# A change to a kernel

A Trainium2 kernel in raw Bass. Each change is traced through the code before it is run; then its result is given, and at the end why.

## The inputs

From the reference program:

~~~python
D_MODEL = 1024
BATCH = 1
SEQ = 256
DEPTH = 1
N_FOX_HEADS = 8
FOX_HEAD_DIM = 64
FOX_WIDTH = N_FOX_HEADS * FOX_HEAD_DIM
N_DIFF_HEADS = 4
DIFF_QK_DIM = 64
DIFF_V_DIM = 2 * DIFF_QK_DIM
DIFF_QK_WIDTH = N_DIFF_HEADS * 2 * DIFF_QK_DIM
DIFF_WIDTH = N_DIFF_HEADS * DIFF_V_DIM
MIX_WIDTH = FOX_WIDTH + DIFF_WIDTH
IN_SIZES = (FOX_WIDTH, FOX_WIDTH, FOX_WIDTH, N_FOX_HEADS,
            DIFF_QK_WIDTH, DIFF_QK_WIDTH, DIFF_WIDTH)
IN_WIDTH = sum(IN_SIZES)
IN_SPLITS = tuple(int(v) for v in np.cumsum(IN_SIZES)[:-1])
ROPE_THETA = 500000.0
ROPE_DIM = DIFF_QK_DIM // 4
D_FF = 2816
FFN_RESIDUAL_WEIGHT = 0.5
Q_BLOCK = 128
RMS_EPS = 1e-6
HG_HEADS = 8
HG_DK = 128
HG_DV = 128
HG_WIDTH = HG_HEADS * HG_DK
HG_CHUNK = 64
AT_HEADS = 8
AT_DH = 128
AT_WIDTH = AT_HEADS * AT_DH
MOBA_BLOCK = 256
MOBA_TOPK = 3
Q_CHUNK = 16
REL_BUCKETS = 32
REL_MAX_DIST = 128
D_FF_2 = -(-8 * D_MODEL // (3 * 256)) * 256
N_BRANCH = 2
NORM_EPS = 1e-6
IN_COLS = sum(IN_SIZES_2)
def setup_inputs(seed=0):
    out = dict(first_inputs(seed))
    for name, value in second_inputs(seed + 1).items():
        if name != "x":
            out[name + "_2"] = value
    return out
def setup_inputs(seed=0):
    import zlib
    import numpy as np
    out = dict(_drawn_inputs(seed))
    spreads = {}
    factors = {'ffn1_post_g': 3.858,
     'mix_post_g': 3.547,
     'fox_forget_b': 8.0,
     'diff_lambda_q1': 8.0,
     'diff_subln_g': 4.626,
     'ffn2_pre_g': 5.476,
     'ffn2_post_g': 7.928,
     'attn_norm_g_2': 5.625,
     'hg_out_norm_g_2': 8.0,
     'q_norm_g_2': 8.0,
     'k_norm_g_2': 8.0,
     'rel_bias_table_2': 5.003,
     'ffn_norm_g_2': 5.363}
    for name, (base, spread) in spreads.items():
        noise = np.random.default_rng([zlib.crc32(name.encode()), seed]).standard_normal(out[name].shape)
        drawn = base * np.exp(spread * noise) if base else spread * noise
        out[name] = __import__('jax').numpy.asarray(drawn.astype(out[name].dtype))
    for name, factor in factors.items():
        out[name] = (out[name] * factor).astype(out[name].dtype)
    return out
~~~

## The kernel

This version passes the check below. Parts that the changes do not touch are left out, as marked.

~~~python
from contextlib import ExitStack
import numpy as np
import concourse.bass as bass
from concourse import mybir
F32 = mybir.dt.float32
F32R = mybir.dt.float32r
BF16 = mybir.dt.bfloat16
U8 = mybir.dt.uint8
ALU = mybir.AluOpType
ACT = mybir.ActivationFunctionType
AX = mybir.AxisListType.X
P = 128
S = 256
TT = S // P
# ... lines 15 to 19 left out
BLK = 512
# ... lines 21 to 67 left out
G_TURN, G_QG, G_KG, G_GAM, G_END = 0, 72, 73, 74, 90
# ... lines 69 to 92 left out
def per(ap, m):
    n = ap.shape[1]
    return ap.rearrange("p (k o) -> p k o", o=1).to_broadcast([ap.shape[0], n, m])
def build(nc, x_d, wg_d, wu_d, wd_d, win_d, wout_d, win2_d, whg_d, wat_d, wout2_d,
          fixed_d, rows_d, post_d, rel_d, level_d, hot_d, out_d, row_d, skew_d):
    with ExitStack() as ctx:
        def sb(name, shape, dt=F32):
            return ctx.enter_context(nc.sbuf_tensor(name, shape, dt))
        def sem(name):
            return ctx.enter_context(nc.semaphore(name))
        level = sb("level", [P, N_RADIX, QN], U8)
        id16 = sb("id16", [P, P], BF16)
# ... lines 105 to 113 left out
        tmp = sb("tmp", [P, 2, BLK])
# ... lines 115 to 134 left out
        mask16 = sb("mask16", [P, P], BF16)
# ... lines 136 to 149 left out
        rden = sb("rden", [P, 12])
        acc = ctx.enter_context(nc.psum_tensor("acc", [P, TT, 2, BLK], F32))
        gu = ctx.enter_context(nc.psum_tensor("gu", [P, TT, BLK], F32))
        tp = ctx.enter_context(nc.psum_tensor("tp", [P, 2, BLK], F32))
        def block_banks(g):
            b = g - 6
            if b < 6:
                return [gu, acc[:, 0, :, :], acc[:, 1, :, :], acc[:, 0, :, :], tp, acc[:, 0, :, :]][g] if b < 0 else \
                    [gu, acc[:, 0, :, :], acc[:, 1, :, :]][b % 3]
            return [gu, tp][b % 2] if b < 14 else [acc[:, 0, :, :], tp][b % 2]
# ... lines 160 to 162 left out
        def heads(ap, n):
            return ap.rearrange("p (h n) -> p h n", h=n)
# ... lines 165 to 177 left out
        rstd_ready, pool_step, dve_step = sem("rstd_ready"), sem("pool_step"), sem("dve_step")
        post_gained = sem("post_gained")
        sil_ready, h_ready, hT_full = sem("sil_ready"), sem("h_ready"), sem("hT_full")
        hT_hi_ready, hT_lo_ready = sem("hT_hi_ready"), sem("hT_lo_ready")
        block_full, gate_sum, up_sum = sem("block_full"), sem("gate_sum"), sem("up_sum")
        gate_scaled, sil_scaled, rstd_turned, rstd_row = (
            sem("gate_scaled"), sem("sil_scaled"), sem("rstd_turned"), sem("rstd_row"))
        acc_bank, gu_first, x_half, post_mean = sem("acc_bank"), sem("gu_first"), sem("x_half"), sem("post_mean")
        evac_a, evac_d = sem("evac_a"), sem("evac_d")
        gate_rows, gate_copied = sem("gate_rows"), sem("gate_copied")
        gate_product, gate_abs, gate_log = sem("gate_product"), sem("gate_abs"), sem("gate_log")
        log_f_ready, decay_sum, aug_ready, aug_out, aug_in, padded = (
            sem("log_f_ready"), sem("decay_sum"), sem("aug_ready"), sem("aug_out"), sem("aug_in"), sem("padded"))
        lb_in, lb_exp, lam_in, lam_exp = sem("lb_in"), sem("lb_exp"), sem("lam_in"), sem("lam_exp")
        roped, moba_normed = sem("roped"), sem("moba_normed")
        qkT_full, qT_ready, kT_ready = sem("qkT_full"), sem("qT_ready"), sem("kT_ready")
        scores_done, logits_ready = sem("scores_done"), sem("logits_ready")
        max_found, nmax_ready, exp_done = sem("max_found"), sem("nmax_ready"), sem("exp_done")
        rden_ready, lam_scaled, other_scaled = sem("rden_ready"), sem("lam_scaled"), sem("other_scaled")
        pT_full, pT_a, pT_d, pv_done, o_out = sem("pT_full"), sem("pT_a"), sem("pT_d"), sem("pv_done"), sem("o_out")
        hg_sig, hg_turned, hg_f, hg_q0 = sem("hg_sig"), sem("hg_turned"), sem("hg_f"), sem("hg_q0")
        hg_q, hg_k, hg_tot, hg_prod, hg_copied = (
            sem("hg_q"), sem("hg_k"), sem("hg_tot"), sem("hg_prod"), sem("hg_copied"))
        hg_y, hg_y0, hg_built, hg_spread, hg_wide = (
            sem("hg_y"), sem("hg_y0"), sem("hg_built"), sem("hg_spread"), sem("hg_wide"))
        hg_cross, hg_o, hg_gate, hg_out = sem("hg_cross"), sem("hg_o"), sem("hg_gate"), sem("hg_out")
        merge_gates, merged = sem("merge_gates"), sem("merged")
        out_in, last_part = sem("out_in"), sem("last_part")
        EXTRA = {}
        for f in (N_FFN1, N_FFN2, N_FFN3):
            EXTRA[f + FFN_PIECES - 1] = 0
        for n in (N_WIN, N_FFN2, N_WIN2, N_FFN3):
            EXTRA[n], EXTRA[n + 1] = 1, 2
        extra_hi = [proj_rounded[:, 0, TOEP:TOEP + PIECE], proj_rounded[:, 0, 4096:4096 + PIECE],
                    proj_rounded[:, 1, 4096:4096 + PIECE]]
        extra_lo = [proj_rounded[:, 1, TOEP:TOEP + PIECE], proj_rounded[:, 0, 4096 + PIECE:4096 + 2 * PIECE],
                    proj_rounded[:, 1, 4096 + PIECE:4096 + 2 * PIECE]]
        def split_weights(k):
            if k in EXTRA:
                return extra_hi[EXTRA[k]], extra_lo[EXTRA[k]]
            return whi[:, k % RING, :], wlo[:, k % RING, :]
        def slot_former(k):
            former = k - RING
            while former in EXTRA:
                former -= RING
            return former
        block = ctx.enter_context(nc.Block())
        def landed(k, r):
            return 32 * (k // RING + (1 if k % RING == 2 else 0)) + 32 * r
        turned = acc[:, 1, :, :]
        def pair(p):
            return (1, 0, 2)[p // 4], p % 4
        def score_banks(p):
            return tp if p in (4, 6) else gu
        def late(p):
            return score_banks(p)[:, 0, :]
        def early(p):
            return score_banks(p)[:, 1, 0:S]
# ... lines 236 to 241 stand in the diff
        def total(m, t, b):
            return wout_banks(b)[:, t, :] if m == 1 else acc[:, t, b, :]
        def laid(p, q0):
            behind = (4, 1, 2)
            q = q0 + 2 + sum(behind) * (p % 4)
            out = []
            for n in behind:
                out.append(list(range(q, q + n)))
                q += n
            if p % 4 == 3:
                out[2] = []
            return out
        def halves(quarters):
            return [q // 2 for q in quarters if q % 2]
        def logits(p):
            return dec_sb[:, :, :] if p % 2 else tmp[:, :, 0:3 * P]
        def win_place(b, t):
            if b < 3:
                return proj[:, t, DQ + b * BLK:DQ + (b + 1) * BLK]
            if b < 5:
                return proj[:, t, (b - 3) * BLK:(b - 2) * BLK]
            return proj[:, t, FV:FV + BLK]
        fox_q, fox_k = ([heads(proj[:, t, at:at + 4 * S], 4) for at in (FOX_EVEN, FOX_ODD)] for t in range(TT))
        decay_rows = xs[0:8, 1, 0:S]
        def fill_bank(u, i):
            if u == T_WOUT:
                return (gu if i < 2 else acc[:, 1, :, :])[:, i % 2, :]
            return {T_FFN2: acc[:, 1, :, :], T_WHG: acc[:, 1, :, :], T_WAT: gu, T_WOUT2: gu}.get(u, tp)[:, i % 2, :]
        def first_bank(i, a):
            return tp[:, a // 2, a % 2 * P:(a % 2 + 1) * P] if i else acc[:, a // 2, a % 2, 0:P]
        def first_place(i, a):
            t, h = FILLS[T_FFN1][i]
            return [x[:, 4 * h + a, t * P:(t + 1) * P] for x in (act_hi, act_lo)]
        def first_gain(i, a):
            at = G_TURN + 4 * FILLS[T_FFN1][i][1] + a
            return cols[:, at:at + 1]
        def scaled_n(f):
            return f - 1
        def turned_place(u, t, h):
            if u in (T_WHG, T_WOUT2):
                return [heads(proj_rounded[:, t, col + h * BLK:col + (h + 1) * BLK], 4) for col in (HF, HG)]
            return [a[:, 4 * h:4 * h + 4, t * P:(t + 1) * P] for a in (act_hi, act_lo)]
        X_TURNS = [T_FFN1, T_WIN, T_FFN2, T_WIN2, T_FFN3]
        def last_hT(h, t):
            return h[:, 2 * t:2 * t + 2, P:2 * P]
        gate, row = tmp[:, 0, :].rearrange("p (a n) -> p a n", a=2), tmp[:, 1, 0:S]
        turned_rstd, turned_hid = acc[:, 1, 0, 0:S], acc[:, 1, 1, :].rearrange("p (a n) -> p a n", a=2)
        def turn_n(u):
            return 4 * u
        POST = 58
        norms = []
        for name in ("pre0", "post0", "pre1", "diff", "post1", "pre2", "post2", "pre3", "moba_q", "moba_k", "hg",
                     "pre4"):
            if name == "diff":
                norms += [(name, i, 2 + 2 * i, 2, 1 / 128) for i in range(4)]
            elif name in ("moba_q", "moba_k"):
                norms += [(name, t, (26 if name == "moba_q" else 42) + 8 * t, 8, 1 / 128) for t in range(TT)]
            else:
# ... lines 300 to 326 left out
        def to_block_end(r, t):
            if r == 0:
                return tmp[:, t, :]
# ... lines 330 to 338 left out
        def _(sp):
# ... lines 340 to 407 left out
            def post_gain(m):
# ... lines 409 to 412 left out
                sp.dma_start(post[:, :], post_d[m:m + 1, :].to_broadcast([P, D])).then_inc(post_in, 16)
# ... lines 414 to 437 left out
        def _(pe):
# ... lines 439 to 486 left out
            def warm_up(n):
                for _ in range(n):
                    pe.matmul(gu[:, 1, :], junk[:, 0:P], junk[:, 0:BLK], start=True, stop=True)
            def first_block():
# ... lines 491 to 502 left out
                def product(j, t, a, rests=None):
                    w_hi, w_lo = (w.rearrange("p (k n) -> p k n", k=4)[:, a, :] for w in split_weights(j))
                    hi, lo = (place[:, a, :] for place in turned_place(u, t, j))
                    pe.matmul(gu[:, t, :], hi, w_hi, start=j == 0 and a == 0, stop=False)
                    pe.matmul(gu[:, t, :], lo, w_hi, start=False, stop=False)
                    if rests is not None:
                        pe.wait_ge(*rests)
                    return pe.matmul(gu[:, t, :], hi, w_lo, start=False, stop=j == 1 and a == 3)
# ... lines 511 to 561 left out
            def ffn(f, n0, u_next):
# ... lines 563 to 569 left out
                def turn_last(t):
                    pe.wait_ge(h_ready, h0 + 2 * NC - 1 + t)
                    for a in range(2):
                        mm = pe.transpose(gu[:, t, a * P:(a + 1) * P], hid[:, t, a * P:(a + 1) * P], idn)
                    mm.then_inc(hT_full, 1)
                def turn_rstd():
                    pe.wait_ge(rstd_ready, norm_n(f"pre{2 * f}", 1))
                    for t in range(TT):
                        mm = pe.transpose(turned_rstd[:, t * P:(t + 1) * P], rstd[:, t:t + 1].to_broadcast([P, P]), idn)
                    mm.then_inc(rstd_turned, 1)
                def features(k, r, banks):
                    pe.wait_ge(lo_ready, k + 1 + 3 * r)
                    w_hi, w_lo = (w.rearrange("p (k n) -> p k n", k=KT) for w in split_weights(k))
                    for a in range(2):
                        for i in range(KT):
                            both = act_in[:, i, :, :].rearrange("p a n -> p (a n)")
                            pe.matmul(banks[:, a, :], w_hi[:, i, a * P:(a + 1) * P], both, start=i == 0, stop=False)
# ... lines 587 to 602 left out
                def last_down(k, t):
# ... lines 604 to 606 left out
                    for b in range(2):
                        if t and b and u_next is None:
                            for c in range(2):
                                at = slice(b * BLK + c * S, b * BLK + (c + 1) * S)
                                for a in range(2):
                                    mm = three(gu[:, c, 0:S], *of_last(a, t), w_hi[:, a, at], w_lo[:, a, at],
# ... lines 613 to 623 left out
                    return tuple(h[:, a, t * P:(t + 1) * P] for h in (hT_hi, hT_lo))
                def of_last(a, t):
                    return tuple(last_hT(h, t)[:, a, :] for h in (act_hi, act_lo))
                features(n0 + 2, 0, tp)
                turn_rstd()
                turn_hidden()
                features(n0 + 3, 0, gu)
                pe.wait_ge(rstd_row, f + 1)
                pe.wait_ge(hT_lo_ready, t0 + 1)
                for t in range(TT):
                    down(n0 + 4, 0, of_step, True, t)
                with pe.Fori(2, NC - 1) as c:
                    pe.wait_ge(gate_sum, s0 + 2 * (c - 1))
                    features(n0 + 5, c - 2, tp)
                    pe.wait_ge(hT_lo_ready, t0 + 2 * c - 1)
                    for t in range(TT):
                        down(n0 + 6, c - 2, of_step, False, t)
                    pe.wait_ge(up_sum, s0 + 2 * (c - 1))
                    features(n0 + 7, c - 2, gu)
                k = n0 + 3 * NC - 4
                pe.wait_ge(gate_sum, s0 + 2 * (NC - 2))
                half(k, 0, tp, 0, 0)
                half(k + 1, 0, tp, 1, 0).then_inc(gu_first, 1)
                half(k, 0, tp, 0, 1)
                half(k + 1, 0, tp, 1, 1)
                pe.wait_ge(up_sum, s0 + 2 * (NC - 2))
                turn_last(0)
                pe.wait_ge(hT_lo_ready, t0 + 2 * NC - 3)
                down(k + 2, 0, of_step, False, 0)
                turn_last(1)
                pe.wait_ge(hT_lo_ready, t0 + 2 * NC - 2)
                last_down(k + 3, 0)
                down(k + 2, 0, of_step, False, 1, ends=u_next is None)
                pe.wait_ge(hT_lo_ready, t0 + 2 * NC - 1)
                last_down(k + 3, 1)
            def turn_qk(p):
                kind, i = pair(p)
                for n in range(2):
                    for h in range(2 if kind == 2 else 1):
                        for t in range(TT):
                            col = ((FQ, FK)[n] + i * P, (DQ, DK)[n] + i * P, (AQ, AK)[n] + i * S + h * P)[kind]
                            mm = pe.transpose(turned[:, n, h * S + t * P:h * S + (t + 1) * P], proj[:, t, col:col + P], idn)
                mm.then_inc(qkT_full, 1)
            def scores(p):
                kind, i = pair(p)
                pe.wait_ge(qT_ready, p + 1)
                pe.wait_ge(kT_ready, p + 1)
                if p == 4:
                    pe.wait_ge(aug_in, 16 * 4)
                if p in (1, 2, 3, 9, 10, 11):
                    pe.wait_ge(o_out, p)
                elif p in (5, 6, 7):
                    pe.wait_ge(o_out, p - 1)
                if p == 5:
                    pe.wait_ge(turn_scaled, scaled_n(turn_n(T_WOUT) + 1))
                for h in range(2):
                    rows_used = AUG if kind == 0 and h == 0 else P
                    if kind == 0:
                        q, k = (a[h][0:rows_used, i, :] for a in (fox_q, fox_k))
# ... lines 683 to 694 stand in the diff
                for h in range(2):
                    for n in range(3):
                        mm = pe.transpose(turned[:, h, n * P:(n + 1) * P], e_sb[:, h, n * P:(n + 1) * P], idn)
                mm.then_inc(pT_full, 1)
            def values(p):
                kind, i = pair(p)
                if p >= 2:
                    pe.wait_ge(o_out, p - 1)
                for h in range(2):
                    wid = 64 if kind == 0 else P
                    col = (FV + i * P + 64 * h, DV + i * P, AV + i * S + h * P)[kind]
                    v = [proj[:, t, col:col + wid] for t in range(TT)]
                    o = [o_place(p, h, t) for t in range(TT)]
                    pe.matmul(o[1], pT_sb[:, h, 0:P], v[0], start=True, stop=False)
                    pe.matmul(o[1], pT_sb[:, h, P:2 * P], v[1], start=False, stop=True)
                    mm = pe.matmul(o[0], pT_sb[:, h, 2 * P:3 * P], v[0], start=True, stop=True)
                mm.then_inc(pv_done, 1)
            def weights_read(p):
                pe.wait_ge(pT_a, p + 1)
                pe.wait_ge(pT_d, p + 1)
            def diff_and_fox():
                left = [(h, a) for h in range(DIFF_FROM, 24) for a in range(4)]
                def behind(n):
                    for _ in range(n):
                        h, a = left.pop(0)
                        block_half(N_WIN, 0, h, tiles=[a])
                units = [(t, a) for t in range(TT) for a in range(4)]
                def products(n):
                    for _ in range(n):
                        t, a = units.pop(0)
                        filled(T_WOUT, t + 1)
                        half(N_WOUT, 0, wout_banks(0), 1, t, tiles=[a], first_j=1)
                behind(DIFF_LEAD[0])
                pe.wait_ge(evac_a, 3)
                pe.wait_ge(evac_d, 3)
                pe.wait_ge(roped, 1)
                turn_qk(0)
                behind(DIFF_LEAD[1])
                for p in range(4):
                    scores(p)
                    behind(DIFF_BEHIND[0])
                    turn_weights(p)
                    behind(DIFF_BEHIND[1])
                    weights_read(p)
                    if p == 3:
                        pe.wait_ge(evac_a, 5)
                        pe.wait_ge(evac_d, 5)
                    turn_qk(p + 1)
                    values(p)
                    behind(DIFF_BEHIND[2])
                scores(4)
                turn_qk(5)
                behind(FOX_LEAD[0])
                pe.wait_ge(src_ready, TT)
                fills(T_WOUT, from_proj(MIX), 0, 1)
                behind(FOX_LEAD[1])
                for p in range(4, 8):
                    if p < 7:
# ... lines 753 to 844 left out
            for f in range(KT):
                both = fgw_split[:, f, :, :].rearrange("p a n -> p (a n)")
                pe.matmul(tp[0:16, 0, 0:S], both, act_hi[:, f, :], start=f == 0, stop=False)
                mm = pe.matmul(tp[0:16, 0, 0:S], both, act_lo[:, f, :], start=False, stop=f == KT - 1)
# ... lines 849 to 852 left out
            for t in range(TT):
                mm = pe.transpose(tp[:, 0, 16 * t:16 * t + 16], tmp[0:16, 1, t * P:(t + 1) * P], idn[0:16, 0:16])
# ... lines 855 to 880 left out
            start_block(T_FFN2, N_FFN2, gu)
# ... lines 882 to 944 left out
            for j in range(2):
                for t in range(TT):
                    half(N_WAT + j, 0, gu, j, t)
# ... lines 948 to 972 left out
            start_block(T_FFN3, N_FFN3, gu)
            ffn(2, N_FFN3, None)
        @block.scalar
        def _(act):
            def hi(k, r=0):
# ... lines 978 to 982 left out
                act.activation(split_weights(k)[0], raw[:, k % RING, :], ACT.Copy).then_inc(hi_ready, 1)
            def fills(u, *which):
                if u in TURN_AFTER:
                    act.wait_ge(piece_used, TURN_AFTER[u])
                for i in which:
                    f = turn_n(u) + i
                    act.wait_ge(turn_scaled, scaled_n(f))
                    act.activation(turned_place(u, *FILLS[u][i])[0], heads(tmp[:, f % 2, :], 4), ACT.Copy)\
# ... lines 991 to 1026 left out
            def ffn(f, n0, n1):
                h0, s0, t0 = 2 * f * NC, 2 * f * (NC - 2), f * (2 * NC - 1)
                def edge_silu(k, c, t):
# ... lines 1030 to 1035 left out
                    act.activation(sil[:, t, :], (tp if c else gu)[:, t, 0:FC], ACT.Silu, scale=rstd[:, t:t + 1])                       .then_inc(sil_ready, 1)
# ... lines 1037 to 1040 left out
                def hidden(c, a):
                    act.wait_ge(h_ready, h0 + 2 * c + 1 + a)
                    act.activation(hT_hi[:, a, :], hid[:, a, :], ACT.Copy).then_inc(hT_hi_ready, 1)
# ... lines 1044 to 1054 left out
                act.activation(row, turned_rstd, ACT.Copy).then_inc(rstd_row, 1)
                act.wait_ge(hT_full, 3 * f + 1)
                act.activation(hT_hi[:, :, :], turned_hid, ACT.Copy).then_inc(hT_hi_ready, 1)
# ... lines 1058 to 1071 left out
                    hidden(c, 1)
                    hi(n0 + 10, c - 2)
                last = n0 + 3 * NC - 1
                hi(last)
                edge_silu(last - 2, NC - 1, 0)
                if n1 is not None:
                    hi(n1)
                edge_silu(last - 2, NC - 1, 1)
                for t in range(TT):
                    if t and n1 is not None:
                        hi(n1 + 1)
                    act.wait_ge(hT_full, 3 * f + 2 + t)
                    act.activation(last_hT(act_hi, t), heads(gu[:, t, 0:S], 2), ACT.Copy).then_inc(hT_hi_ready, 1)
            def evac(g, used, dst):
                act.wait_ge(piece_used, used)
                src = block_banks(g)[:, 0, :]
                act.activation(dst, heads(src, 8) if len(dst.shape) == 3 else src, ACT.Copy, scale=rstd[:, 0:1])\
                   .then_inc(evac_a, 1)
            def block_out(n0, g0, h):
                j = h // 2
                if h % 2 and j % 2:
                    b = j // 2
                    evac(g0 + b, n0 + j + 1, win_place(b, 0) if g0 == 0 else proj[:, 0, b * BLK:(b + 1) * BLK])
            def next_hi(n0, g0, h):
                if h % 2:
                    hi(n0 + h // 2 + RING)
            def after(n0, g0, h):
                block_out(n0, g0, h)
                next_hi(n0, g0, h)
            def q_out(p):
                kind, i = pair(p)
                act.wait_ge(qkT_full, p + 1)
                if kind == 1:
                    act.activation(qd_sb[0:64, 0, :], turned[0:64, 0, 0:S], ACT.Copy, scale=FOX_SCALE)
                    act.activation(qd_sb[64:P, 1, :], turned[64:P, 0, 0:S], ACT.Copy, scale=FOX_SCALE).then_inc(qT_ready, 1)
                elif kind == 0:
                    act.activation(fox_q[0][0:64, i, :], turned[0:64, 0, 0:S], ACT.Copy, scale=FOX_SCALE)
                    act.activation(fox_q[1][64:P, i, :], turned[64:P, 0, 0:S], ACT.Copy, scale=FOX_SCALE)\
                       .then_inc(qT_ready, 1)
                else:
                    act.activation(q_sb[:, :, :], heads(turned[:, 0, :], 2), ACT.Copy,
                                   scale=cols[:, G_QG:G_QG + 1]).then_inc(qT_ready, 1)
            def exps(p):
                act.wait_ge(nmax_ready, p + 1)
                if p:
                    act.wait_ge(pT_full, p)
                    act.wait_ge(rden_ready, p)
                src = logits(p)
                for h in range(2):
                    lt = late(p)[:, h * S:(h + 1) * S] if p < 8 else src[:, h, 0:S]
                    el = early(p)[:, h * P:(h + 1) * P] if p < 8 else src[:, h, S:3 * P]
                    n = 4 * (p % 2)
                    act.activation(e_sb[:, h, 0:S], lt, ACT.Exp, bias=nmx[:, n + h:n + h + 1], accum_out=den[:, h:h + 1])
                    last = act.activation(e_sb[:, h, S:3 * P], el, ACT.Exp, bias=nmx[:, n + 2 + h:n + 3 + h],
                                          accum_out=den[:, 2 + h:3 + h])
                last.then_inc(exp_done, 1)
            def weights_out(p):
                act.wait_ge(pT_full, p + 1)
                if p:
# ... lines 1131 to 1136 stand in the diff
                        src = proj[:, t, MIX + BLK + i * P:MIX + BLK + (i + 1) * P]
                        n = 2 * i + t
                        ins = act.activation(junk[:, n * P:(n + 1) * P], src, ACT.Square, accum_out=sums[:, 2 + n:3 + n])
                    ins.then_inc(head_sums, 1)
                block_out(N_WIN, 0, 11)
                next_hi(N_WIN, 0, 11)
                act.wait_ge(padded, 1)
                q_out(0)
                exps(0)
# ... lines 1146 to 1168 stand in the diff
                next_hi(N_WIN, 0, 21)
                fills(T_WOUT, 0)
                block_out(N_WIN, 0, 23)
                fills(T_WOUT, 1)
                for p in range(4, 8):
                    weights_out(p)
                    if p < 6:
                        q_out(p + 2)
                    if p < 7:
                        exps(p + 1)
                    if p == 4:
                        next_hi(N_WIN, 0, 23)
            def attention_between(p0, n0, g0, h0):
                block_out(n0, g0, h0 - 1)
                q_out(p0)
                next_hi(n0, g0, h0 - 1)
                for p in range(p0, p0 + 4):
                    here = [halves(q) for q in laid(p, 2 * h0)]
                    exps(p)
                    for h in here[0][:-1]:
                        after(n0, g0, h)
                    block_out(n0, g0, here[0][-1])
                    weights_out(p)
                    next_hi(n0, g0, here[0][-1])
                    for h in here[1]:
                        block_out(n0, g0, h)
                        if p < p0 + 3:
                            next_hi(n0, g0, h)
                    if p < p0 + 3:
                        q_out(p + 1)
                    for h in here[2]:
                        after(n0, g0, h)
                return here[1]
            def load_table(n, function):
                act.activation(warm[:, n:n + 1], mhalf[:, 0:1], function)
            def first_hi(j, a, n):
                cut = slice(a * BLK, (a + n) * BLK)
                act.wait_ge(part_in[2 * j + a // 2], 32)
                act.activation(split_weights(j)[0][:, cut], raw[:, j, cut], ACT.Copy)\
                   .then_inc(hi_ready if a + n == 4 else part_hi, 1)
            def first_turned(i, *tiles):
                for a in tiles:
                    if a == 3 or i and a == 2:
                        act.wait_ge(turn_full, i + 1)
                    else:
                        act.wait_ge(tile_turned, 4 if i else a + 1)
                    ins = act.activation(first_place(i, a)[0], first_bank(i, a), ACT.Copy, scale=first_gain(i, a))
                    if a == 3:
                        ins.then_inc(act_hi_ready, 1)
                    elif i == 0 or a == 1:
                        ins.then_inc(tile_hi, 1)
            def first_setup():
                act.wait_ge(row_product, 1)
                act.activation(proj[0:8, 0, 0:S], acc[0:8, 0, 0, 0:S], ACT.Copy).then_inc(row_copied, 1)
                act.wait_ge(row_copied, 1)
                act.wait_ge(row_padded, 1)
                act.dma_start(row_d, proj[0:8, 0, 0:TOEP]).then_inc(row_out, 16)
                act.wait_ge(tail_in, 16 * 3)
                act.activation(fgw_split[:, :, 0, :], fgw[:, :, :], ACT.Copy).then_inc(act_setup, 1)
# ... lines 1228 to 1245 left out
            act.dma_start(skew_d.rearrange("(p h n) -> p h n", p=P, h=8),
                          row_d.rearrange("(o h) n -> o h n", o=1).to_broadcast([P, 8, TOEP])).then_inc(rows_spread, 16)
# ... lines 1248 to 1256 left out
            act.activation(lf[:, 2, :, :], lf[:, 1, :, :], ACT.Exp, scale=-1.0).then_inc(gate_log, 1)
# ... lines 1258 to 1277 left out
            for t in range(TT):
# ... lines 1279 to 1281 left out
                act.activation(proj[:, t, HF:HF + D], z, ACT.Sigmoid, scale=-1.0).then_inc(hg_sig, 1)
                act.wait_ge(hg_turned, 2 * t + 2)
                act.activation(proj[:, t, HQ:HQ + D], q, ACT.Copy, scale=HG_SCALE).then_inc(hg_q0, 1)
# ... lines 1285 to 1299 left out
            def spread(r, t):
# ... lines 1301 to 1305 left out
                for i, at in ((1, QY), (0, QX), (2, QZ)):
                    n = (3 - i) * m
                    place = hg_queries(t)[:, :, at:at + n * P // (4 * m)].rearrange("p h (b n) -> p h b n", n=n)
                    ins = act.activation(place[:, :, :, 0:m], q[:, :, :, (i + 1) * m:(i + 2) * m], ACT.Copy)
# ... lines 1310 to 1327 left out
            for t in range(TT):
                act.wait_ge(hg_prod, HG_BANK_USES + t + 1)
                act.activation(attnT[0:64, 2 * t, :, 64:P], heads(acc[0:64, t, 0, :], 8), ACT.Copy).then_inc(hg_wide, 1)
# ... lines 1331 to 1335 left out
            act.activation(attnT[:, 1, :, :], heads(acc[:, 0, :, :].rearrange("p b n -> p (b n)"), 8), ACT.Copy)\
# ... lines 1337 to 1379 left out
        def _(pool):
# ... lines 1381 to 1421 left out
            pool.dma_start(rows[:, :], rows_d.to_broadcast([P, R_END])).then_inc(tail_in, 16)
# ... lines 1423 to 1428 left out
            for t in range(TT):
                qk = proj[:, t, DQ:DQ + D].rearrange("p (g n) -> p g n", g=16)
                x1, x2 = qk[:, :, 0:8], qk[:, :, 8:16]
                c, s = (rest[:, C - P + 8 * t:C - P + 8 * t + 8].rearrange("p (o n) -> p o n", o=1).to_broadcast([P, 16, 8])
# ... lines 1433 to 1466 left out
            for t in range(TT):
                v = heads(proj[:, t, AK:AK + D], 8)
# ... lines 1469 to 1472 left out
            for t in range(TT):
                pool.dma_start(heads(proj[:, t, HI:HI + D], 8),
# ... lines 1475 to 1480 left out
        def _(dve):
# ... lines 1482 to 1497 left out
            def fill_scaled(u, i):
# ... lines 1499 to 1503 left out
                dve.tensor_tensor(heads(tmp[:, f % 2, :], 4), heads(fill_bank(u, i), 4),
                                  per(cols[:, at:at + 4], P), ALU.mult).then_inc(turn_scaled, 1)
            def fill_rest(u, i):
# ... lines 1507 to 1509 left out
                dve.tensor_tensor(rest, heads(tmp[:, f % 2, :], 4), hi.bitcast(F32), ALU.subtract)\
# ... lines 1511 to 1568 left out
            def ffn(f, n0, n1):
                h0, s0, t0 = 2 * f * NC, 2 * f * (NC - 2), f * (2 * NC - 1)
                def product(c, t):
# ... lines 1572 to 1576 left out
                    dve.scalar_tensor_tensor(out=hid[:, t, :], in0=(tp if c else gu)[:, t, FC:2 * FC], scalar=rstd[:, t:t + 1],
# ... lines 1578 to 1584 left out
                def up_parts(k, r, c, a):
# ... lines 1586 to 1589 left out
                    dve.tensor_reduce(hid[:, a, :], gu[:, a, :].rearrange("p (two n) -> p n two", two=2), AX, ALU.add)                       .then_inc(up_sum, 1)
# ... lines 1591 to 1631 left out
                for t in range(TT):
                    dve.wait_ge(hT_hi_ready, t0 + 2 * NC - 2 + t)
                    dve.tensor_tensor(last_hT(act_lo, t), heads(gu[:, t, 0:S], 2), last_hT(act_hi, t).bitcast(F32),
                                      ALU.subtract).then_inc(hT_lo_ready, 1)
            def evac(g, used, dst):
                dve.wait_ge(piece_used, used)
                src = block_banks(g)[:, 1, :]
                dve.tensor_scalar(dst, heads(src, 8) if len(dst.shape) == 3 else src, rstd[:, 1:2], None, ALU.mult)\
# ... lines 1640 to 1652 left out
            def k_out(p):
                kind, i = pair(p)
                dve.wait_ge(qkT_full, p + 1)
                if kind == 1:
                    dve.tensor_copy(k_sb[:, 0, :], turned[:, 1, 0:S]).then_inc(kT_ready, 1)
                elif kind == 0:
                    dve.tensor_copy(fox_k[0][0:64, i, :], turned[0:64, 1, 0:S])
                    dve.tensor_copy(fox_k[1][64:P, i, :], turned[64:P, 1, 0:S]).then_inc(kT_ready, 1)
                else:
                    dve.tensor_scalar(k_sb[:, :, :], heads(turned[:, 1, :], 2), cols[:, G_KG:G_KG + 1], None, ALU.mult)\
                       .then_inc(kT_ready, 1)
            def late_maxima(p):
                dve.wait_ge(scores_done, p + 1)
                n = 4 * (p % 2)
                dve.tensor_reduce(mx[:, n:n + 2], heads(late(p), 2), AX, ALU.max)
            def maxima(p, late_found=False):
                dve.wait_ge(scores_done, p + 1)
                lt, el = heads(late(p), 2), heads(early(p), 2)
                if p >= 8:
                    if p >= 10:
                        dve.wait_ge(exp_done, p - 1)
                    i, dst = p - 8, logits(p)
                    b = [heads(proj[:, t, HI + i * S:HI + (i + 1) * S], 2) for t in range(TT)]
                    for t in range(TT):
                        dve.scalar_tensor_tensor(out=dst[:, :, t * P:(t + 1) * P], in0=lt[:, :, t * P:(t + 1) * P],
                                                 scalar=MOBA_SCALE, in1=b[t], op0=ALU.mult, op1=ALU.add)
                    dve.scalar_tensor_tensor(out=dst[:, :, S:3 * P], in0=el, scalar=MOBA_SCALE, in1=b[1],
                                             op0=ALU.mult, op1=ALU.add).then_inc(logits_ready, 1)
                    dve.wait_ge(logits_ready, i + 1)
                    lt, el = dst[:, :, 0:S], dst[:, :, S:3 * P]
                n = 4 * (p % 2)
                if not late_found:
                    dve.tensor_reduce(mx[:, n:n + 2], lt, AX, ALU.max)
                dve.tensor_reduce(mx[:, n + 2:n + 4], el, AX, ALU.max).then_inc(max_found, 1)
                dve.wait_ge(max_found, p + 1)
                if p >= 2:
                    dve.wait_ge(exp_done, p - 1)
                dve.tensor_scalar(nmx[:, n:n + 4], mx[:, n:n + 4], -1.0, None, ALU.mult).then_inc(nmax_ready, 1)
            def weights_out(p):
                n = 6 * (p % 2)
                if pair(p)[0] == 1:
                    reciprocals(p)
                    dve.wait_ge(rden_ready, p + 1)
                    dve.tensor_scalar(rden[:, n + 4:n + 6], rden[:, n + 1:n + 4:2], lam[:, 5:6], None, ALU.mult)\
                       .then_inc(lam_scaled, 1)
                dve.wait_ge(pT_full, p + 1)
                if p:
                    dve.wait_ge(pv_done, p)
                dve.tensor_copy(pT_sb[:, 1, :], turned[:, 1, 0:3 * P]).then_inc(pT_d, 1)
                if pair(p)[0] != 1:
                    reciprocals(p)
            def reciprocals(p):
                n = 6 * (p % 2)
                dve.wait_ge(exp_done, p + 1)
                dve.reciprocal(rden[:, n:n + 4], den[:, :]).then_inc(rden_ready, 1)
            def output(p):
                kind, i = pair(p)
                dve.wait_ge(pv_done, p + 1)
                o = [[o_place(p, h, t) for t in range(TT)] for h in range(2)]
# ... lines 1712 to 1721 stand in the diff
                    if kind == 1:
                        dve.wait_ge(other_scaled, TT * i + t + 1)
                    for h in range(1 if kind == 1 else 2):
                        r = rden[:, n + (0 if t else 2) + h:n + (0 if t else 2) + h + 1]
                        col = (MIX + i * P + 64 * h, MIX + BLK + i * P, AQ + i * S + h * P)[kind]
                        if kind == 1:
                            ins = dve.scalar_tensor_tensor(out=proj[:, t, col:col + P], in0=o[0][t], scalar=r,
                                                           in1=tmp[:, 0, t * P:(t + 1) * P], op0=ALU.mult, op1=ALU.subtract)
                        else:
                            wid = 64 if kind == 0 else P
                            ins = dve.tensor_scalar(proj[:, t, col:col + wid], o[h][t], r, None, ALU.mult)
                ins.then_inc(o_out, 1)
            def diff_and_fox():
                def normed(i):
                    dve.wait_ge(rstd_ready, norm_n("diff", i))
                    for t in range(TT):
                        d = proj[:, t, MIX + BLK + i * P:MIX + BLK + (i + 1) * P]
                        ins = dve.tensor_scalar(d, d, rstd[:, 2 + 2 * i + t:3 + 2 * i + t], None, ALU.mult)
                        if i == 3:
                            ins.then_inc(src_ready, 1)
                block_out(N_WIN, 0, 11)
                k_out(0)
                next_lo(N_WIN, 0, 11)
                maxima(0)
                weights_out(0)
                k_out(1)
                output(0)
                maxima(1)
                block_out(N_WIN, 0, 15)
                next_lo(N_WIN, 0, 13)
                weights_out(1)
                k_out(2)
                output(1)
                maxima(2)
                next_lo(N_WIN, 0, 15)
                normed(0)
                weights_out(2)
                k_out(3)
                output(2)
                block_out(N_WIN, 0, 19)
                maxima(3)
                next_lo(N_WIN, 0, 17)
                normed(1)
                weights_out(3)
                normed(2)
                k_out(4)
                output(3)
                maxima(4)
                normed(3)
                k_out(5)
                half_lo(N_WOUT, 0)
                fill_scaled(T_WOUT, 0)
                fill_scaled(T_WOUT, 1)
                half_lo(N_WOUT, 1)
                block_out(N_WIN, 0, 23)
                fill_rest(T_WOUT, 0)
                weights_out(4)
                late_maxima(5)
# ... lines 1780 to 1848 left out
            def first_setup():
                dve.wait_ge(tail_in, 16 * 3)
                dve.wait_ge(fixed_in, 16)
                dve.tensor_copy(id16[:, :], idn)
                dve.tensor_copy(mask16[:, :], mask)
# ... lines 1854 to 1882 left out
            dve.tensor_copy(tmp[0:16, 1, 0:S], tp[0:16, 0, 0:S]).then_inc(gate_copied, 1)
# ... lines 1884 to 1887 left out
            for n in range(2):
                q1, k1 = (rows[:, R_LAM + (2 * n + a) * 64:R_LAM + (2 * n + a + 1) * 64] for a in range(2))
                ins = dve.tensor_tensor_reduce(tmp[:, 0, n * 64:(n + 1) * 64], q1, k1, 1.0, 0.0, ALU.mult, ALU.add,
# ... lines 1891 to 1935 left out
            for t in range(TT):
                dve.wait_ge(hg_sig, t + 1)
                f, k = heads(xs[:, t, :], 8), heads(proj[:, t, HF:HF + D], 8)
# ... lines 1939 to 1949 left out
            def decays(r, t, i, n):
                f = block_decay(r, t).rearrange("p (h b four) -> p h b four", h=8, four=4)
                return f[:, :, :, i:i + 1].to_broadcast([P, 8, P // (4 * RADIX[r]), n])
# ... lines 1953 to 1973 left out
            def decay_keys(r, t):
# ... lines 1975 to 1981 left out
                dve.tensor_tensor(k[:, :, 0:2, :], k[:, :, 0:2, :],
                                  end.rearrange("p b (two o) -> p b two o", o=1).to_broadcast([P, D // (4 * m), 2, m]), ALU.mult)
                dve.tensor_tensor(k[:, :, 2, :], k[:, :, 2, :], f[:, :, 3:4].to_broadcast([P, D // (4 * m), m]), ALU.mult)                   .then_inc(hg_k, 1)
            def decay_across():
# ... lines 1986 to 1990 left out
                dve.tensor_tensor(k, k, of_tile[0][:, :, 1:2].to_broadcast([P, 8, 64]), ALU.mult).then_inc(hg_k, 1)
# ... lines 1992 to 1994 left out
                dve.tensor_tensor(q, q, of_tile[1][:, :, 0:1].to_broadcast([P, 8, 64]), ALU.mult).then_inc(hg_q, 1)
            def keep_diagonal(t):
                dve.wait_ge(hg_prod, t + 1)
                dve.tensor_tensor(attnT[:, 2 * t, :, :], heads(acc[:, t, :, :].rearrange("p b n -> p (b n)"), 8),
                                  idn.rearrange("p (o n) -> p o n", o=1).to_broadcast([P, 8, P]), ALU.mult)                   .then_inc(hg_copied, 1)
            def keep_four(r, t, hh):
# ... lines 2001 to 2004 left out
                for i, at in enumerate((QX, QY, QZ)):
                    wide = (3 - i) * P // 4
                    ins = dve.copy_predicated(to[:, :, (i + 1) * m:4 * m],
                                              level[:, r:r + 1, at:at + wide].to_broadcast([P, 4, wide]),
# ... lines 2009 to 2012 left out
            def square_sums(name, t):
                dve.wait_ge(head_squares, head_n(name, t) - head_n("diff", 3))
                at = {"moba_q": 26, "moba_k": 42, "hg": 10}[name] + 8 * t
                dve.tensor_reduce(sums[:, at:at + 8], heads(xs[:, t, :], 8), AX, ALU.add).then_inc(head_sums, 1)
# ... lines 2017 to 2056 left out
            for t in range(TT):
                dve.wait_ge(rstd_ready, norm_n("moba_q", t))
                v = heads(proj[:, t, AQ:AQ + D], 8)
# ... lines 2060 to 2064 left out
            for t in range(TT):
                dve.wait_ge(rstd_ready, norm_n("hg", t))
                dve.tensor_tensor(heads(proj[:, t, HQ:HQ + D], 8), heads(acc[:, t, :, :].rearrange("p b n -> p (b n)"), 8),
# ... lines 2068 to 2093 left out
            def merge_at(b):
# ... lines 2095 to 2097 left out
                link(dve.tensor_tensor(gate, (gu, tp)[b][:, :, :], gate, ALU.mult))
# ... lines 2099 to 2125 left out
            dve.tensor_tensor(last[:, 0:S], last[:, 0:S], gu[:, 0, 0:S], ALU.add).then_inc(x_half, 1)
            dve.wait_ge(piece_used, N_END)
            dve.tensor_tensor(last[:, S:BLK], last[:, S:BLK], gu[:, 1, 0:S], ALU.add).then_inc(x_half, 1)
def kernel(**inputs):
# ... lines 2130 to 2138 left out
        return np.repeat(of(name, P, 1), times, axis=1)
# ... lines 2140 to 2167 left out
    d = {n: nc.dram_tensor("in_" + n, a.shape, mybir.dt.from_np(a.dtype), kind="ExternalInput").ap() for n, a in arrays.items()}
    out = nc.dram_tensor("out", (S, D), F32, kind="ExternalOutput").ap()
    skew = nc.dram_tensor("skew", (P * 8 * TOEP,), F32, kind="Internal").ap()
    row = nc.dram_tensor("bias_rows", (8, TOEP), F32, kind="Internal").ap()
# ... lines 2172 to 2177 left out
~~~

## The check

Each version is built for the chip and then run in the instruction-level simulator with its race detector on. The run must end, and the outputs must be finite and agree with the reference within bounds. A version can fail by a data race, a semaphore race, a deadlock, NaN or inf, wrong values, a read of memory that it has not written, or a refusal by the build. The simulator fills memory that was never written with NaN and refuses most reads of bytes that still belong to an earlier tile.

## Change 1, to the kernel above

~~~diff
--- before.py
+++ after.py
@@ -236,6 +236,8 @@
         def o_place(p, h, t):
             if pair(p)[0] == 0:
                 return score_banks(p)[:, 1, S + (2 * h + t) * 64:S + (2 * h + t + 1) * 64]
+            if pair(p)[0] == 1:
+                return gu[:, h, t * P:(t + 1) * P]
             return gu[:, 0, (2 * h + t) * P:(2 * h + t + 1) * P]
         def wout_banks(b):
             return (acc[:, 0, :, :], tp)[b]
@@ -683,12 +685,13 @@
                     else:
                         q, k = (qd_sb if kind == 1 else q_sb)[:, h, :], k_sb[:, 0 if kind == 1 else h, :]
                     lt, el = late(p)[:, h * S:(h + 1) * S], early(p)[:, h * P:(h + 1) * P]
-                    mm = pe.matmul(lt, q[:, P:S], k, start=True, stop=kind == 2)
-                    if kind < 2:
-                        mm = pe.matmul(lt[:, P:S], id16[:, :], mask16[:, :], start=False, stop=True)
-                    mm = pe.matmul(el, q[:, 0:P], k[:, 0:P], start=True, stop=kind == 2)
-                    if kind < 2:
-                        mm = pe.matmul(el, id16[:, :], mask16[:, :], start=False, stop=True)
+                    alone = kind == 2
+                    pe.matmul(lt, q[:, P:S], k, start=alone or h == 0, stop=alone, skip_group_check=not alone)
+                    mm = pe.matmul(el, q[:, 0:P], k[:, 0:P], start=alone or h == 0, stop=alone, skip_group_check=not alone)
+                if kind < 2:
+                    both = mask16.rearrange("p (o n) -> p o n", o=1).to_broadcast([P, 2, P])
+                    pe.matmul(heads(late(p), 2)[:, :, P:S], id16[:, :], both, start=False, stop=True, skip_group_check=True)
+                    mm = pe.matmul(heads(early(p), 2), id16[:, :], both, start=False, stop=True, skip_group_check=True)
                 mm.then_inc(scores_done, 1)
             def turn_weights(p):
                 pe.wait_ge(exp_done, p + 1)
@@ -1131,6 +1134,14 @@
                     act.wait_ge(pv_done, p)
                 act.activation(pT_sb[:, 0, :], turned[:, 0, 0:3 * P], ACT.Copy).then_inc(pT_a, 1)
             def diff_and_fox():
+                def others(p):
+                    n = 6 * (p % 2) + 4
+                    act.wait_ge(pv_done, p + 1)
+                    act.wait_ge(lam_scaled, p + 1)
+                    for t in range(TT):
+                        r = n + (0 if t else 1)
+                        act.activation(tmp[:, 0, t * P:(t + 1) * P], o_place(p, 1, t), ACT.Copy, scale=rden[:, r:r + 1])\
+                           .then_inc(other_scaled, 1)
                 def squares(i):
                     act.wait_ge(o_out, i + 1)
                     for t in range(TT):
@@ -1146,23 +1157,27 @@
                 next_hi(N_WIN, 0, 13)
                 weights_out(0)
                 q_out(1)
+                others(0)
                 exps(1)
                 block_out(N_WIN, 0, 15)
                 weights_out(1)
                 next_hi(N_WIN, 0, 15)
                 q_out(2)
+                others(1)
                 squares(0)
                 next_hi(N_WIN, 0, 17)
                 exps(2)
                 weights_out(2)
                 squares(1)
                 q_out(3)
+                others(2)
                 block_out(N_WIN, 0, 19)
                 next_hi(N_WIN, 0, 19)
                 exps(3)
                 squares(2)
                 weights_out(3)
                 q_out(4)
+                others(3)
                 squares(3)
                 q_out(5)
                 exps(4)
@@ -1712,10 +1727,6 @@
                 n = 6 * (p % 2)
                 if kind == 1:
                     dve.wait_ge(lam_scaled, i + 1)
-                    for t in range(TT):
-                        r = n + 4 + (0 if t else 1)
-                        dve.tensor_scalar(tmp[:, 0, t * P:(t + 1) * P], o[1][t], rden[:, r:r + 1], None, ALU.mult)\
-                           .then_inc(other_scaled, 1)
                 else:
                     dve.wait_ge(rden_ready, p + 1)
                 for t in range(TT):
~~~

### Trace

1. The hunks, in diff order.
 - `o_place`: the kind-1 result moves from `gu[:, 0, (2h+t)*P]` to `gu[:, h, t*P]`, so head 1 goes to gu bank 1, columns 0 to 255.
 - `scores`: for kinds 0 and 1, `start` is set at h == 0 only; the mask is added by one matmul for both heads with a stride-0 `mask16`; `skip_group_check` appears.
 - ACT `others(p)`: waits `pv_done` and `lam_scaled`, reads gu bank 1 and `rden`, writes `tmp[:, 0, 0:256]`, increments `other_scaled`.
 - Four calls, after `q_out(1)` to `q_out(4)`.
 - DVE `output`: the loop that did the same work is removed.

2. Which pairs are affected? `pair(p)` is `(1, 0, 2)[p // 4], p % 4`: p 0..3 are kind 1, 4..7 kind 0, 8..11 kind 2. For kind 2, `alone` gives start=True, stop=True and no mask, as before.

3. Do the start flags keep the sums? Take p=0. `late(0)` is gu bank 0, 512 columns; `early(0)` is gu bank 1, columns 0 to 255. The order is lt h0 (start, columns 0..255), el h0 (start, columns 0..127), lt h1 (no start, 256..511), el h1 (no start, 128..255). The Trainium skill (PSUM) states that `first_mm` clears the bits of the whole bank on the quadrants written, and that a later matmul without it overwrites where the bit is clear. All outputs cover 128 partitions. Head 1 therefore overwrites stale data, and head 0's bits stay set because no second start touches the bank. The mask matmuls then find set bits and add. For p=4 and p=6 the banks are those of tp, with the same columns. This closes.

4. Does the joined mask hit the same elements? Before: `lt[:, P:S]`, late columns 128..255 and 384..511, and all of `el`. Now `heads(late(p), 2)[:, :, P:S]` is [128, 2, 128] on the same columns, and `heads(early(p), 2)` covers 0..127 and 128..255. The moving operand is [128, 2, 128], 256 columns, within the 512 limit and one bank per output. Both operands are bf16. A broadcast source is only read, and `mask16` is written in `first_setup` by `dve.tensor_copy(mask16[:, :], mask)`. `mask16.rearrange` is called on the tensor rather than on a slice; the printed code otherwise rearranges slices or APs. A tensor is itself described as accepting `rearrange`, so nothing printed speaks against it, though some risk remains. `scores_done` goes on the last matmul, and matmuls complete in program order by the Trainium skill (TensorE).

5. Does `values(p)` overwrite scores still being read in gu bank 1? For p=1, PE runs `scores(1)`, then `turn_weights(1)` with `pe.wait_ge(exp_done, p + 1)`. `exps(1)` reads late and early after `nmax_ready`, which follows the maxima. So both readers are finished before `values(1)`. Within `values`, each of o[1] (two matmuls) and o[0] completes its sum before the next start in that bank. Closed.

6. Can the next scores overwrite a result that ACT still reads? `scores(1..3)` wait `o_out` at p. `output(p-1)` increments it after `dve.wait_ge(other_scaled, TT * i + t + 1)`; for t=1, i=0 that is 2, ACT's second read. For p=4 the scores go to tp. p=5 uses gu and waits `o_out` at 4, behind `output(3)` and `other_scaled` 8. The T_WOUT fill of gu waits `src_ready` at TT, from `normed(3)`, which follows `output(3)`. Closed.

7. Is there a bank conflict between ACT and DVE? `others(p)` reads `o_place(p, 1, t)`, bank 1. After the first `other_scaled`, DVE reads `o[0][0]`, bank 0, while ACT may read t=1 in bank 1. These banks differ. Under the old placement both would have been in bank 0; the first hunk separates them. PE meanwhile runs `behind` pieces: with h up to 23, b = 3..5, and `block_banks` gives acc 0, tp, acc 0. `turn_qk` writes acc 1. None is gu.

8. Is `tmp[:, 0, 0:256]` safe across engines? `others(p)` must not overwrite what `output(p-1)` reads. `others(p)` waits `pv_done` at p+1; `values(p)` follows `scores(p)`, which waited `o_out` at p, incremented by the last DVE operation of `output(p-1)`. For p=0 an earlier writer is the lambda product on `tmp[:, 0, n * 64:...]` by DVE; `lam_scaled` is incremented by an operation that uses `lam[:, 5:6]`, made from that product. DVE's `fill_scaled(T_WOUT, 0)` later follows `output(3)`. Pool's lines are partly left out, but `pe.wait_ge(roped, 1)` precedes `turn_qk(0)`, so the rope work is ordered.

9. Are the scalars right? Old column: 6*(p%2) + 4 + (0 if t else 1). New: n = 6*(p%2)+4, r = n + (0 if t else 1). Equal. `lam_scaled` rises once per p on the tensor_scalar that writes `rden[n+4:n+6]`, so the wait at p+1 covers it. Slot reuse at p+2 follows `output(p)` on DVE, itself behind `other_scaled`. A [P,1] scale on an ACT copy from PSUM is legal. `other_scaled` reaches 2, 4, 6, 8, matching waits 1..8, with one incrementing engine.

10. Can the ACT queue lock? ACT runs `q_out(1)`, which needs `qkT_full` 2, then `others(0)`. PE issues `turn_qk(p + 1)` and straight afterwards `values(p)`; no `behind` stands between. `values(p)` for p >= 2 waits `o_out` at p-1, already implied by `scores(p)`. `lam_scaled` precedes `pT_d` on DVE, and PE has waited for `pT_d` in `weights_read`. Thus each `others(p)` is met without later ACT work.

11. The DVE side: `output(0)` comes after `k_out(1)` and waits for `others(0)`, ahead of `exps(1)` on ACT. For p=3, `normed(2)` needs `squares(2)`, which ACT runs before `weights_out(3)`; `squares(3)` waits `o_out` 4 and comes after `others(3)`. `q_out(5)` stays behind it, and PE reaches `turn_qk(5)` after `scores(4)`, whose input `q_out(4)` precedes `others(3)`. `next_hi(N_WIN, 0, 17)` was already behind `squares(0)` and `q_out(2)`, so the added wait brings no new cycle.

12. Weighing. No fault was found in flags, banks, order or counts. The riskiest new access is ACT's read of gu bank 1 beside DVE's read of gu; `return gu[:, h, t * P:(t + 1) * P]` keeps them in separate banks, and `o_out`, which follows `other_scaled`, keeps the next scores in gu behind both. A residual risk is the builder's acceptance of the mask operand. The forecast is that the version passes.

Verdict before the run: it passes the check (chance of passing: 84 in 100).

### Result

The version passed the check. It also gave the right result on a Trainium2 chip.

## Why change 1 passed

A near version failed with a data race:

~~~text
PsumBankConflict: PSUM bank conflict (core 0): DVE READ(gu) and the earlier Activation READ(gu) both use PSUM bank 4, partitions 0-31, and nothing orders them: the earlier instruction is Activation instruction #138 and engine DVE is only synchronized with Activation instructions through #137.
Prior Instruction I-4355 : ACT Activation out=[dt.float32@tmp_set+128:[[1024, 128], [1, 128]]] in=[dt.float32@gu_set+384:[[1024, 128], [1, 128]], 0, dt.float32@rden_set+4:[[12, 128], [1, 1]], 0] func=ActivationFunctionType.Copy  update:S[other_scaled]++1
[cut]
~~~

From that version to this one:

~~~diff
--- before.py
+++ after.py
@@ -237,4 +237,6 @@
             if pair(p)[0] == 0:
                 return score_banks(p)[:, 1, S + (2 * h + t) * 64:S + (2 * h + t + 1) * 64]
+            if pair(p)[0] == 1:
+                return gu[:, h, t * P:(t + 1) * P]
             return gu[:, 0, (2 * h + t) * P:(2 * h + t + 1) * P]
         def wout_banks(b):
~~~

The weakest point is the moment after ACT's first copy in `others(p)`. DVE's `dve.wait_ge(other_scaled, TT * i + t + 1)` asks for 1 at p=0, t=0, so DVE may read `o[0][0]` while ACT still makes its second copy. Nothing orders these two reads.

The added line `return gu[:, h, t * P:(t + 1) * P]` keeps them apart: head 0 lies in gu's first bank and head 1 in its second.

The near version used `gu[:, 0, (2 * h + t) * P:...]`, which puts h=1, t=1 at column 384. The message names exactly that operand, `gu_set+384`, as the Activation read that updates `other_scaled`. It reports DVE synchronized through #137 but not #138: the first copy is covered, the second is not. The DVE read is likely `o[0][0]`, since the message does not print its operand.

The deciding rule stands in the message and in the Trainium skill (PSUM): two engines may not access one bank and quadrant together, reads against reads included.

In the kernel before the change, DVE made both copies and the final reads, so one engine read the bank.

For p = 0 to 2, `scores(p + 1)` is held off both banks by `o_out`, which follows the wait for the second copy; `scores(4)` writes tp instead, and `scores(5)`, back in gu, waits for `o_out` at 4.

The trace in hindsight. The forecast was right. Step 7 decided it: after the first `other_scaled`, DVE can read `o[0][0]` while ACT reads t=1, and the banks differ. It also noted that the old placement would have put both in bank 0, which the near version's run confirms.



The result settles step 4's doubt about `mask16.rearrange` and the stride-0 operand: the build accepts them. Step 7's range for `behind` rests on `DIFF_FROM`, which is left out. Step 8's link from the lambda product in `tmp` to `lam[:, 5:6]` also rests on left-out lines.

To carry over. When part of a PSUM read moves from one engine to another, check whether the two engines' reads share a bank during the interval that a per-tile semaphore leaves open, even when their columns differ.
